# A change to a kernel

A Trainium2 kernel in Tile for eight cores. Each change is traced through the code before it is run; then its result is given, and at the end why.

## The inputs

From the reference program:

~~~python
D_MODEL = 2048
BATCH = 1
SEQ = 256
DEPTH = 1
HEAD_DIM = 64
Q_CHUNK = 128
A_CONFIGS = ((128, 1), (512, 4), (2048, 16))
N_A_GROUPS = len(A_CONFIGS)
A_HEADS_PER_GROUP = 4
A_HEADS = N_A_GROUPS * A_HEADS_PER_GROUP
A_BLOCK = 128
B_HEADS = 8
MOBA_BLOCK = 256
MOBA_TOPK = 3
C_KV_HEADS = 3
C_GROUP = 4
C_HEADS = C_KV_HEADS * C_GROUP
CMP_STRIDE = 16
CMP_LEN = 2 * CMP_STRIDE
CMP_HIDDEN = 128
SLC_BLOCK = 64
SLC_TOPN = 16
WIN = 512
FORCE_SCORE = 1e9
N_HEADS = A_HEADS + B_HEADS + C_HEADS
MIX_WIDTH = N_HEADS * HEAD_DIM
A_WIDTH = 3 * A_HEADS * HEAD_DIM
B_WIDTH = 3 * B_HEADS * HEAD_DIM
C_Q_WIDTH = C_HEADS * HEAD_DIM
C_KV_WIDTH = 6 * C_KV_HEADS * HEAD_DIM
C_GATE_WIDTH = 3 * C_HEADS
IN_WIDTH = A_WIDTH + B_WIDTH + C_Q_WIDTH + C_KV_WIDTH + C_GATE_WIDTH
D_FF = 5632
CONV_WIDTH = 3
N_BUCKETS = 32
T5_MAX_DIST = 2048
EPS = 1e-6
NEG = -1e30
Q_SCALE = HEAD_DIM ** -0.5
kernel_name = "hybrid_dilated_moba_nsa_convffn"
_drawn_inputs = setup_float32
def setup_float32(seed: int = 0) -> dict:
    key = jax.random.key(0)
    ks = jax.random.split(key, 14)
    nrm = jax.random.normal
    f32 = jnp.float32
    return {
        "x": nrm(ks[0], (BATCH, SEQ, D_MODEL), f32),
        "rel_table": 0.5 * nrm(ks[1], (N_HEADS, N_BUCKETS), f32),
        "w_in": nrm(ks[2], (DEPTH, D_MODEL, IN_WIDTH), f32) * D_MODEL ** -0.5,
        "w_out": nrm(ks[3], (DEPTH, MIX_WIDTH, D_MODEL), f32) * MIX_WIDTH ** -0.5,
        "cmp_w1": nrm(ks[4], (DEPTH, 2, CMP_LEN * HEAD_DIM, CMP_HIDDEN), f32) * (CMP_LEN * HEAD_DIM) ** -0.5,
        "cmp_w2": nrm(ks[5], (DEPTH, 2, CMP_HIDDEN, HEAD_DIM), f32) * CMP_HIDDEN ** -0.5,
        "cmp_pe": 0.5 * nrm(ks[6], (DEPTH, 2, CMP_LEN, HEAD_DIM), f32),
        "norm_attn": 1.0 + 0.05 * nrm(ks[7], (DEPTH, D_MODEL), f32),
        "norm_mlp": 1.0 + 0.05 * nrm(ks[8], (DEPTH, D_MODEL), f32),
        "w_up": nrm(ks[9], (DEPTH, D_MODEL, 2 * D_FF), f32) * D_MODEL ** -0.5,
        "conv_w": nrm(ks[10], (DEPTH, CONV_WIDTH, 2 * D_FF), f32) * CONV_WIDTH ** -0.5,
        "conv_b": 0.02 * nrm(ks[11], (DEPTH, 2 * D_FF), f32),
        "w_down": nrm(ks[12], (DEPTH, D_FF, D_MODEL), f32) * D_FF ** -0.5,
        "norm_final": 1.0 + 0.05 * nrm(ks[13], (D_MODEL,), f32),
    }
def setup_float32(seed=0):
    import zlib
    import numpy as np
    out = dict(_drawn_inputs(seed))
    spreads = {}
    factors = {'norm_attn': 3.355, 'conv_b': 3.863, 'norm_mlp': 3.653}
    for name, (base, spread) in spreads.items():
        noise = np.random.default_rng([zlib.crc32(name.encode()), seed]).standard_normal(out[name].shape)
        drawn = base * np.exp(spread * noise) if base else spread * noise
        out[name] = __import__('jax').numpy.asarray(drawn.astype(out[name].dtype))
    for name, factor in factors.items():
        out[name] = (out[name] * factor).astype(out[name].dtype)
    return out
def setup_inputs():
    return {k: jnp.asarray(v).astype(jnp.bfloat16) for k, v in setup_float32(0).items()}
~~~

## The kernel

This version passes the check below.

~~~python
import contextlib
import math
import numpy as np
from concourse import bass, mybir
from concourse.expressions import smax
F32 = mybir.dt.float32
BF = mybir.dt.bfloat16
I32 = mybir.dt.int32
AF = mybir.ActivationFunctionType
ALU = mybir.AluOpType
AX = mybir.AxisListType
GROUP = [list(range(8))]
ALL8 = ("core_a", "core_b", "hbm")
EPS = 1e-6
NEG = -1e30
def input_shard_spec():
    return {
        "rel_table": (ALL8, None),
        "w_out": (None, None, ALL8),
        "w_down": (None, None, ALL8),
        "norm_final": (ALL8,),
        "norm_mlp": (None, ALL8),
    }
def _bucket(d):
    n = np.maximum(d, 0)
    nf = np.maximum(n, 1).astype(np.float32)
    large = 16 + (np.log(nf / np.float32(16)) / np.float32(math.log(128.0)) * 16).astype(np.int32)
    return np.where(n < 16, n, np.minimum(large, 31))
def _consts():
    d = np.arange(384) - 127
    onehot = np.zeros((8, 33, 384), np.float32)
    bk = _bucket(d)
    for p in range(8):
        onehot[p, bk, np.arange(384)] = 1.0
        ok = d >= 0
        if p == 0:
            ok = ok & (d <= 128)
        elif p == 1:
            ok = ok & (d % 4 == 0)
        elif p == 2:
            ok = ok & (d % 16 == 0)
        onehot[p, 32] = np.where(ok, 0.0, NEG)
        onehot[p, :32, ~ok] = 0.0
    eye = np.eye(128, dtype=np.float32)
    bf = np.concatenate([eye, eye[::-1]], 1)
    cm = np.full((128, 2, 4, 32), NEG, np.float32)
    cm[:, :, :, 15] = -1e29
    for t in range(256):
        for n in range(15):
            if 16 * n + 31 <= t:
                cm[t % 128, t // 128, :, n] = 0.0
    bf = np.concatenate([bf, cm.reshape(128, 256)], 1)
    flags = np.zeros((8, 128, 8), np.float32)
    offs = np.zeros((8, 16), np.int32)
    for p in range(8):
        c = 1.0 if p >= 5 else 0.0
        a = 1.0 if p < 3 else 0.0
        flags[p] = [c, 1 - c, 0.5 * c, 0.5 * c, 0.5 * c + 1 - c, 0.5 * c, a, 1 - a]
        offs[p, 14:16] = [c, 1 - c]
        if p < 5:
            q, k, v = (768 * p, 768 * p + 256, 768 * p + 512) if p < 3 else tuple(
                b + 256 * (p - 3) for b in (2304, 2816, 3328))
            offs[p, :3] = [q, k, v]
        else:
            g = p - 5
            kv = [4608 + 192 * i + 64 * g for i in range(6)]
            offs[p, 0] = 3840 + 256 * g
            offs[p, 3:10] = [kv[2], kv[4], kv[0], kv[1], kv[3], kv[5], 5708 + 12 * g]
    import ml_dtypes
    b16 = ml_dtypes.bfloat16
    return onehot.astype(b16), bf.astype(b16), flags, offs
def kernel(tc, ins, outs):
    nc = tc.nc
    onehot_np, bf_np, flags_np, offs_np = _consts()
    onehot_d = nc.inline_tensor(onehot_np, "c_onehot")
    bf_d = nc.inline_tensor(bf_np, "c_bf")
    flags_d = nc.inline_tensor(flags_np, "c_flags")
    offs_d = nc.inline_tensor(offs_np, "c_offs")
    out = outs[0]
    x = ins["x"]
    pid = nc.partition_id()
    sb = tc.sbuf_pool(name="sbuf", bufs=1)
    wk = tc.sbuf_pool(name="work", bufs=3)
    pp = tc.psum_pool(name="ps", bufs=6)
    po = tc.psum_pool(name="po", bufs=1)
    with sb as S, wk as W, pp as P, po as PO, tc.manual_schedule(), contextlib.ExitStack() as ag1:
        def bank():
            return P.tile([128, 512], F32, name="bank")
        def obank(i):
            return PO.tile([128, 512], F32, name="ob%d" % i)
        last = [None]
        def tc_last():
            return last[0]
        def mm(o_, l_, r_, st_, sp_=False):
            last[0] = nc.tensor.matmul(o_, lhsT=l_, rhs=r_, start=st_, stop=sp_, skip_group_check=True)
        def warm(n, t):
            pb = bank()
            for _ in range(n):
                i_ = nc.tensor.matmul(pb[:, 0:256], lhsT=t[:, 0:128], rhs=t[:, 0:256], start=True, stop=True, skip_group_check=True)
            return i_
        x_t = S.tile([128, 2, 2048], BF, name="x_t")
        cbf = S.tile([128, 512], BF, name="cbf")
        flg = S.tile([128, 8], F32, name="flg")
        oh = S.tile([33, 384], BF, name="oh")
        relT = S.tile([33, 4], BF, name="relT")
        rows1 = S.tile([128, 128], BF, name="rows1")
        rows2 = S.tile([46, 128], BF, name="rows2")
        rowsp = S.tile([128, 128], BF, name="rowsp")
        wq = S.tile([128, 16, 256], BF, name="wq")
        wkk = S.tile([128, 16, 256], BF, name="wkk")
        wv = S.tile([128, 16, 256], BF, name="wv")
        w1 = S.tile([128, 2, 16, 128], BF, name="w1")
        mhalf = S.tile([128, 2], F32, name="mhalf")
        dum = S.tile([128, 2], F32, name="dum")
        xv = x[0].rearrange("(q p) c -> p q c", p=128)
        nc.scalar.dma_start(out=rows1[0:16, :], in_=ins["norm_attn"][0, :].rearrange("(a b) -> a b", b=128))
        nc.scalar.dma_start(out=cbf[:], in_=bf_d[:, :])
        nc.vector.memset(relT[32:33, :], 1.0)
        nc.vector.memset(mhalf[:], -0.5)
        nc.scalar.activation(dum[:], mhalf[:], AF.Exp)
        nc.vector.memset(wv[:, :, 192:256], 0.0)
        for c4 in range(4):
            nc.sync.dma_start(out=x_t[:, :, 512 * c4:512 * c4 + 512], in_=xv[:, :, 512 * c4:512 * c4 + 512])
        with nc.allow_non_contiguous_dma(reason="tiny table"):
            nc.scalar.dma_start(out=relT[0:32, :], in_=ins["rel_table"][:, :].rearrange("h b -> b h"))
        nc.scalar.dma_start(out=oh[:], in_=onehot_d[bass.ds(pid, 1), :, :].rearrange("a p f -> (a p) f"))
        nc.scalar.dma_start(out=flg[:], in_=flags_d[bass.ds(pid, 1), :, :].rearrange("a p f -> (a p) f"))
        eye = cbf[:, 0:128]
        anti = cbf[:, 128:256]
        ev_s = S.tile([128, 8, 16], F32, name="ev_s")
        ev1 = [S.tile([128, 8, 256], BF, name="ev1_%d" % i) for i in range(2)]
        cc = ag1.enter_context(tc.collective(replica_groups=GROUP, shared_outs=[ev_s[:], ev1[0][:], ev1[1][:]], sems=3))
        sm = cc.sems
        w_in = ins["w_in"][0].rearrange("(k p) c -> p k c", p=128)
        def off(v, n):
            return nc.s_assert_within(v, 0, 5796 - n, skip_runtime_bounds_check_because="linear in the core index")
        p = nc.sync.partition_id()
        over = smax(p - 3, 0)
        notA, isC = (p + 5) // 8, (p + 3) // 8
        isAB = 1 - isC
        lin = p * 768 - over * 512
        o_q = off(lin + isC * 1024, 256)
        for kq in range(2):
            nc.sync.dma_start(out=wq[:, 8 * kq:8 * kq + 8, :], in_=w_in[:, 8 * kq:8 * kq + 8, bass.ds(o_q, 256)])
        o_k, o_v = off(lin + 256 + notA * 256, 256), off(lin + 512 + notA * 512, 256)
        kvg = smax(p - 5, 0)
        kv0 = kvg * 64 + 4608
        SYNC = mybir.DependencyInfo(mybir.DependencyClass.Sync, mybir.DependencyReason.DATA)
        chain = []
        def after(dma, ins_):
            if ins_ is not None:
                tc.add_manual_dep(dma.ins, ins_.ins.name, SYNC, reason="keep the DMA queues short for the exchanges")
        def chained(dma):
            if len(chain) >= 3:
                after(dma, chain[-3])
            chain.append(dma)
        def slot(dst, s, o):
            chained(nc.sync.dma_start(out=dst[:, :, 64 * s:64 * s + 64], in_=w_in[:, :, bass.ds(off(o, 64), 64)], cond=isC))
        ab_ = []
        for dst, o in ((wkk, o_k), (wv, o_v)):
            for kq in range(2):
                ab_.append(nc.sync.dma_start(out=dst[:, 8 * kq:8 * kq + 8, :], in_=w_in[:, 8 * kq:8 * kq + 8, bass.ds(o, 256)], cond=isAB))
                if dst is wv:
                    after(ab_[-1], ab_[-3])
        for s, i in enumerate((2, 4, 0, 1)):
            slot(wkk, s, kv0 + 192 * i)
        slot(wv, 2, kvg * 12 + 5708)
        def load_w1(i):
            for k in range(2):
                chained(nc.sync.dma_start(out=w1[:, i, 8 * k:8 * k + 8], in_=ins["cmp_w1"][0, i].rearrange("(i p) h -> p i h", p=128)[:, 8 * k:8 * k + 8, :]))
        load_w1(0)
        slot(wv, 0, kv0 + 192 * 3)
        slot(wv, 1, kv0 + 192 * 5)
        load_w1(1)
        w2 = S.tile([128, 3, 64], BF, name="w2")
        nc.gpsimd.dma_start(out=rowsp[0:32, :], in_=ins["cmp_pe"][0].rearrange("a (i l) e -> (a i) (l e)", l=2))
        for i, j in enumerate((0, 0, 1)):
            nc.gpsimd.dma_start(out=w2[:, i], in_=ins["cmp_w2"][0, j])
        wo = S.tile([128, 16, 256], BF, name="wo")
        xs = S.tile([128, 2, 256], BF, name="xs")
        nf = S.tile([128, 256], BF, name="nf")
        wu = S.tile([128, 16, 1280], BF, name="wu")
        wmix = S.tile([128, 16, 2, 64], BF, name="wmix")
        w_up = ins["w_up"][0].rearrange("(s m p) c -> p m s c", p=128, m=2)
        wuv = wu[:].rearrange("p (s m) c -> p m s c", m=2)
        wd = S.tile([128, 6, 8, 256], BF, name="wd")
        def load_wu(n, gate_=None):
            m, sg, j = n // 8, n % 8 // 2, n % 2
            ss = slice(2 * sg, 2 * sg + 2)
            d_ = nc.sync.dma_start(out=wuv[:, m, ss, 640 * j:640 * j + 640], in_=w_up[:, m, ss, bass.ds(pid * 704 + 5632 * j, 640)])
            after(d_, gate_)
            return d_
        def load_mix(j):
            nc.sync.dma_start(out=wmix[:, :, j, :], in_=ins["w_up"][0].rearrange("(k p) c -> p k c", p=128)[:, :, bass.ds(pid * 704 + 5632 * j + 640, 64)])
        wdr = ins["w_down"][0].rearrange("(c r) f -> r c f", c=8)
        def load_wd():
            for b in range(6):
                n = 128 if b < 5 else 64
                nc.sync.dma_start(out=wd[0:n, b], in_=wdr[128 * b:128 * b + n])
        qz = S.tile([128, 4, 256], BF, name="qz")
        K1 = S.tile([128, 2, 256], BF, name="K1")
        K2 = S.tile([128, 256], BF, name="K2")
        vz1 = [S.tile([128, 4, 128], BF, name="vz1%d" % st) for st in range(2)]
        vz2 = [S.tile([128, 2, 128], BF, name="vz2%d" % st) for st in range(2)]
        gv4 = S.tile([128, 4, 32], BF, name="gv4")
        gk = S.tile([128, 32], BF, name="gk")
        kc2 = S.tile([128, 2, 256], BF, name="kc2")
        vcb = S.tile([128, 2, 128], BF, name="vcb")
        act = S.tile([128, 6, 256], BF, name="act")
        ubs = [S.tile([128, 2, 258], BF, name="ub%d" % i) for i in range(3)]
        onesf = S.tile([128, 128], F32, name="onesf")
        onesb = S.tile([128, 8], BF, name="onesb")
        nc.vector.memset(onesf[:], 1.0)
        nc.vector.memset(qz[:], 0.0)
        nc.vector.memset(K2[64:128, :], 0.0)
        nc.vector.memset(K1[0:64, 0, :], 0.0)
        for t_ in (kc2, vcb, gv4, gk, vz1[0], vz1[1], vz2[0], vz2[1]):
            nc.vector.memset(t_[:], 0.0)
        nc.vector.memset(onesb[:], 1.0)
        for u in ubs:
            nc.vector.memset(u[:, :, 0:2], 0.0)
        def rows_T(rows, n, name, bk=None):
            v = (bk or obank(0))[:].bitcast(BF)[:, 0:128]
            nc.tensor.transpose(v[:, 0:n], rows[0:n, :], eye[0:n, 0:n])
            t = S.tile([128, n], F32, name=name)
            nc.vector.tensor_copy(t[:], v[:, 0:n])
            return t
        g1 = rows_T(rows1, 16, "g1")
        H = S.tile([128, 4, 256], BF, name="H")
        def hankel():
            pv = obank(1)
            nc.tensor.matmul(pv[0:4, 0:384], lhsT=relT[:], rhs=oh[:], start=True, stop=True)
            vec = S.tile([4, 384], BF, name="vec")
            nc.vector.tensor_copy(vec[:], pv[0:4, 0:384])
            vap = vec[:]
            for h in range(4):
                src = vec[h:h + 1, :]
                nc.gpsimd.dma_start(out=H[:, h, :], in_=bass.AP(src.tensor, src.offset, [list(src.ap[0]), [1, 128], [1, 256]]))
        xT = S.tile([128, 16, 256], BF, name="xT")
        ssp = S.tile([128, 2, 4], F32, name="ssp")
        jk = S.tile([128, 2, 512], BF, name="sqjunk")
        for kb in range(4):
            pt = [bank(), bank()]
            v = [t[:].bitcast(BF).rearrange("p (k t) -> p k t", k=4) for t in pt]
            for k in range(4):
                for q in range(2):
                    nc.tensor.transpose(v[k % 2][:, k // 2, 128 * q:128 * q + 128], x_t[:, q, 128 * (4 * kb + k):128 * (4 * kb + k) + 128], eye)
            if kb == 2:
                hankel()
            if kb == 3:
                r2a = rows_T(rowsp, 32, "r2a", obank(0))
            for k in (0, 1, 2, 3):
                kt = 4 * kb + k
                if k % 2:
                    nc.vector.tensor_scalar(xT[:, kt, :], v[k % 2][:, k // 2, :], g1[:, kt:kt + 1], None, op0=ALU.mult)
                else:
                    nc.scalar.activation(xT[:, kt, :], v[k % 2][:, k // 2, :], AF.Copy, scale=g1[:, kt:kt + 1])
            sl = slice(512 * kb, 512 * kb + 512)
            nc.scalar.activation(jk[:, 0], x_t[:, 0, sl], AF.Square, accum_out=ssp[:, 0, kb:kb + 1])
            nc.vector.tensor_tensor_reduce(jk[:, 1], x_t[:, 1, sl], x_t[:, 1, sl], 1.0, 0.0, ALU.mult, ALU.add, ssp[:, 1, kb:kb + 1])
        def rstd_of(ssq, name, n=2):
            t = S.tile([128, n], F32, name=name + "_m")
            nc.vector.tensor_scalar(t[:], ssq, 1.0 / 2048, EPS, op0=ALU.mult, op1=ALU.add)
            r = S.tile([128, n], F32, name=name)
            nc.gpsimd.tensor_tensor(r[:], t[:], mhalf[:, 0:n], op=ALU.pow)
            return r
        def bcast_rows(r, pb, name):
            for q in range(2):
                dg = W.tile([128, 128], F32, name="diagf")
                nc.vector.tensor_scalar(dg[:], eye, r[:, q:q + 1], None, op0=ALU.mult)
                mm(pb[:, 128 * q:128 * q + 128], onesf[:], dg[:], True, True)
            t = S.tile([128, 256], F32, name=name)
            nc.scalar.activation(t[:], pb[:, 0:256], AF.Copy)
            return t
        ssq1 = S.tile([128, 2], F32, name="ssq1")
        nc.vector.tensor_reduce(ssq1[:], ssp[:], op=ALU.add, axis=AX.X)
        rstd1 = rstd_of(ssq1[:], "rstd1")
        hr1 = S.tile([128, 2], F32, name="hr1")
        nc.gpsimd.tensor_scalar(hr1[:], rstd1[:], 0.5, None, op0=ALU.mult)
        pq = [bank(), bank()]
        def projQ(m, kq):
            for kt in range(8 * kq, 8 * kq + 8):
                mm(pq[m][:, 0:256], wq[:, kt, 128 * m:128 * m + 128], xT[:, kt, :], kt == 0, kt == 15)
        projQ(0, 0)
        projQ(1, 0)
        projQ(0, 1)
        projQ(1, 1)
        rbc1 = bcast_rows(rstd1, obank(0), "rbc1")
        for m in range(2):
            for hh in range(2):
                ps_ = slice(64 * hh, 64 * hh + 64)
                nc.vector.scalar_tensor_tensor(qz[ps_, 2 * m + hh, :], in0=pq[m][ps_, 0:256], scalar=0.125, in1=rbc1[ps_, :], op0=ALU.mult, op1=ALU.mult)
        def projT(m):
            pb = bank()
            for kt in range(16):
                mm(pb[:, 0:256], wkk[:, kt, 128 * m:128 * m + 128], xT[:, kt, :], kt == 0, kt == 15)
            return pb
        T0 = S.tile([128, 256], BF, name="T0")
        T1 = S.tile([128, 256], BF, name="T1")
        T0s = S.tile([128, 256], BF, name="T0s")
        sst = S.tile([128, 16], F32, name="sst")
        stats = sst[:].rearrange("p (s q h) -> p s q h", s=2, q=2)
        st2 = S.tile([128, 2, 2, 4], F32, name="st2")
        Pall = S.tile([128, 8, 384], BF, name="Pall")
        gate = S.tile([128, 2, 4, 3], F32, name="gate")
        gdb = [S.tile([128, 2, 4], F32, name="gdb%d" % i) for i in range(2)]
        def scores(br, h):
            kk = (T0[:] if h == 0 else K1[:, h // 2, :]) if br == 0 else (T0[:] if h % 2 else K2[:])
            sp = bank()
            mm(sp[:, 128:384], qz[:, h, 128:256], kk, True)
            mm(sp[:, 0:128], qz[:, h, 0:128], kk[:, 0:128], False)
            mm(sp[:, 0:128], H[:, h, 0:128], anti, False, True)
            mm(sp[:, 256:384], H[:, h, 0:128], anti, False)
            mm(sp[:, 128:256], H[:, h, 128:256], anti, False, True)
            return sp
        def softmax(br, h, sp):
            nm, dn = (stats[:, 0], stats[:, 1]) if br == 0 else (st2[:, 0], st2[:, 1])
            for q, sl in ((0, slice(0, 128)), (1, slice(128, 384))):
                nc.vector.reduce_max(nm[:, q, h:h + 1], sp[:, sl], axis=AX.X, negate=True)
            for q, sl in ((0, slice(0, 128)), (1, slice(128, 384))):
                nc.scalar.activation(Pall[:, 4 * br + h, sl], sp[:, sl], AF.Exp, bias=nm[:, q, h:h + 1], accum_out=dn[:, q, h:h + 1])
        pb = projT(0)
        nc.vector.tensor_tensor(T0[:], pb[:, 0:256], rbc1[:], op=ALU.mult)
        s00, s11, s13 = scores(0, 0), scores(1, 1), scores(1, 3)
        nc.scalar.activation(K2[0:64, :], T0[64:128, :], AF.Copy)
        nc.vector.tensor_scalar(T0s[64:128, :], T0[0:64, :], flg[0:64, 0:1], None, op0=ALU.mult)
        nc.vector.scalar_tensor_tensor(K1[64:128, 0, :], in0=T0[64:128, :], scalar=flg[64:128, 1:2], in1=T0s[64:128, :], op0=ALU.mult, op1=ALU.add)
        s01, s10 = scores(0, 1), scores(1, 0)
        softmax(0, 0, s00)
        nc.vector.tensor_scalar(T0s[0:64, :], T0[0:64, :], flg[0:64, 0:1], None, op0=ALU.mult)
        softmax(0, 1, s01)
        pb = projT(1)
        softmax(1, 1, s11)
        softmax(1, 3, s13)
        softmax(1, 0, s10)
        nc.vector.tensor_tensor(T1[:], pb[:, 0:256], rbc1[:], op=ALU.mult)
        nc.vector.scalar_tensor_tensor(K1[:, 1, :], in0=T1[:], scalar=flg[:, 1:2], in1=T0s[:], op0=ALU.mult, op1=ALU.add)
        for half, i in ((0, 0), (1, 0), (0, 1), (1, 1)):
            n = 256 - half
            nc.gpsimd.tensor_copy(kc2[64 * half:64 * half + 64, i, 0:n], T1[64 * i:64 * i + 64, half:256])
        kcp = S.tile([128, 2, 16, 16], BF, name="kcp")
        for i in range(2):
            base = kc2[:, i, :]
            src = bass.AP(base.tensor, base.offset, [list(base.ap[0]), [2, 16], [16, 15]])
            nc.gpsimd.tensor_tensor(kcp[:, i, :, 0:15], src, r2a[:, 16 * i:16 * i + 16].unsqueeze(2).broadcast_to([128, 16, 15]), op=ALU.add)
        pvb = [obank(0), obank(1)]
        def projG(st):
            for kt in range(16):
                mm(pvb[st][:, 128:256], xT[:, kt, 128 * st:128 * st + 128], wv[:, kt, 128:256], kt == 0, kt == 15)
        projG(0)
        s02, s03, s12 = scores(0, 2), scores(0, 3), scores(1, 2)
        softmax(0, 2, s02)
        softmax(0, 3, s03)
        cc.remote_dma_broadcast_einops(ev_s[:], sst[:], remote_sem=sm[0], repeat="R p f -> S p R f")
        softmax(1, 2, s12)
        projG(1)
        V4 = [S.tile([128, 256], BF, name="V4%d" % st) for st in range(2)]
        PTall = S.tile([128, 2, 2048], BF, name="x_t")[:].rearrange("p a b -> p (a b)")[:, 0:3072].rearrange("p (u c) -> p u c", u=8)
        def scale_d(br, h, e):
            D = W.tile([128, 2, 128], BF, name="D" if e is nc.vector else "Dp")
            for q in range(2):
                e.tensor_scalar(D[:, q], eye, gdb[br][:, q, h:h + 1], None, op0=ALU.mult)
            return D
        def turn(br, h, D):
            tp = bank()
            for b in range(3):
                mm(tp[:, 128 * b:128 * b + 128], Pall[:, 4 * br + h, 128 * b:128 * b + 128], D[:, min(b, 1)], b == 0, True)
            nc.scalar.activation(PTall[:, 4 * br + h], tp[:, 0:384], AF.Copy)
        def projV(st):
            for kt in range(16):
                mm(pvb[st][:, 0:128], xT[:, kt, 128 * st:128 * st + 128], wv[:, kt, 0:128], kt == 0, kt == 15)
            nc.scalar.activation(V4[st][:], pvb[st][:, 0:256], AF.Copy, scale=rstd1[:, st:st + 1])
            o2 = vz2[st][:, 0, :]
            nc.gpsimd.tensor_copy(bass.AP(o2.tensor, o2.offset, [list(o2.ap[0]), [192, 2], [1, 64]]),
                                  V4[st][:, 64:128].unsqueeze(1).broadcast_to([128, 2, 64]))
        def spread(st):
            v0 = W.tile([128, 64], BF, name="v0")
            nc.vector.tensor_scalar(v0[:], V4[st][:, 0:64], flg[:, 0:1], None, op0=ALU.mult)
            for par in range(2):
                o1 = vz1[st][:, par, 64 * par:64 * par + 64]
                nc.vector.scalar_tensor_tensor(bass.AP(o1.tensor, o1.offset, [list(o1.ap[0]), [256, 2], [1, 64]]),
                                               in0=V4[st][:].rearrange("p (a b e) -> p b a e", a=2, b=2)[:, par], scalar=flg[:, 1:2],
                                               in1=v0[:].unsqueeze(1).broadcast_to([128, 2, 64]), op0=ALU.mult, op1=ALU.add)
        hsq = S.tile([128, 2, 15], F32, name="hsq")
        hth = S.tile([128, 2, 15], F32, name="hth")
        def hidden(i):
            hp = bank()
            for j in range(16):
                mm(hp[:, 0:15], w1[:, i, j, :], kcp[:, i, j, 0:15], j == 0, j == 15)
            nc.scalar.activation(hsq[:, i], hp[:, 0:15], AF.Square)
            return hp[:, 0:15]
        def gelu1(i, hv):
            nc.vector.tensor_scalar(hsq[:, i], hsq[:, i], 0.044715, 1.0, op0=ALU.mult, op1=ALU.add)
        def gelu2(i, hv):
            nc.vector.tensor_tensor(hsq[:, i], hv, hsq[:, i], op=ALU.mult)
            nc.scalar.activation(hth[:, i], hsq[:, i], AF.Tanh, scale=0.7978845608028654)
        hk = hidden(0)
        th = [S.tile([128, 12], F32, name="th%d" % st) for st in range(2)]
        for st in range(2):
            nc.scalar.activation(th[st][:], pvb[st][:, 180:192], AF.Tanh, scale=hr1[:, st:st + 1])
        gelu1(0, hk)
        nc.vector.reciprocal(gdb[1][:], st2[:, 1])
        nc.vector.reciprocal(gdb[0][:], stats[:, 1])
        gelu2(0, hk)
        for st in range(2):
            nc.vector.scalar_tensor_tensor(
                gate[:, st], in0=th[st][:].rearrange("p (h b) -> p h b", h=4), scalar=flg[:, 2:3],
                in1=flg[:, 3:6].unsqueeze(1).broadcast_to([128, 4, 3]), op0=ALU.mult, op1=ALU.add)
        nc.vector.tensor_tensor(gdb[1][:], gdb[1][:], gate[:, :, :, 2], op=ALU.mult)
        nc.vector.tensor_tensor(gdb[0][:], gdb[0][:], gate[:, :, :, 1], op=ALU.mult)
        nc.vector.scalar_tensor_tensor(gk[:, 0:15], in0=hth[:, 0], scalar=1.0, in1=hk, op0=ALU.add, op1=ALU.mult)
        d13, d03 = scale_d(1, 3, nc.gpsimd), scale_d(0, 3, nc.gpsimd)
        d10 = scale_d(1, 0, nc.vector)
        projV(0)
        kp = bank()
        mm(kp[:, 0:32], w2[:, 0:2, :].rearrange("p a e -> p (a e)"), gk[:], True, True)
        sc = bank()
        mm(sc[:, 0:256], eye, cbf[:, 256:512], True)
        kc = S.tile([128, 32], BF, name="kc")
        nc.vector.tensor_scalar(kc[:], kp[:, 0:32], 0.5, None, op0=ALU.mult)
        turn(1, 0, d10)
        d11 = scale_d(1, 1, nc.vector)
        for q in range(2):
            for h in range(4):
                o_ = 128 * q + 32 * h
                mm(sc[:, o_:o_ + 32], qz[:, h, 128 * q:128 * q + 128], kc[:], False, True)
        projV(1)
        turn(1, 1, d11)
        scv = sc[:, 0:256].rearrange("p (g n) -> p g n", n=32)
        mc = S.tile([128, 8], F32, name="mc")
        nc.vector.tensor_reduce(mc[:], scv, op=ALU.max, axis=AX.X)
        d12 = scale_d(1, 2, nc.vector)
        pc = S.tile([128, 8, 32], F32, name="pc")
        nc.vector.tensor_tensor(pc[:], scv, mc[:].unsqueeze(2).broadcast_to([128, 8, 32]), op=ALU.subtract)
        nc.scalar.activation(pc[:], pc[:], AF.Exp)
        d00 = scale_d(0, 0, nc.vector)
        turn(1, 2, d12)
        hw = hidden(1)
        turn(0, 0, d00)
        gelu1(1, hw)
        dc = S.tile([128, 8], F32, name="dc")
        nc.vector.tensor_reduce(dc[:], pc[:], op=ALU.add, axis=AX.X)
        gelu2(1, hw)
        d01 = scale_d(0, 1, nc.vector)
        nc.vector.reciprocal(dc[:], dc[:])
        nc.vector.scalar_tensor_tensor(gv4[:, :, 0:15], in0=hth[:, 1].unsqueeze(1).broadcast_to([128, 4, 15]), scalar=1.0,
                                       in1=hw.unsqueeze(1).broadcast_to([128, 4, 15]), op0=ALU.add, op1=ALU.mult)
        turn(0, 1, d01)
        mm(kp[:, 64:128], gv4[:].rearrange("p a e -> p (a e)"), w2[:, 2, :], True, True)
        turn(1, 3, d13)
        dcv = dc[:].rearrange("p (q h) -> p q h", q=2)
        nc.vector.tensor_tensor(dcv, dcv, gate[:, :, :, 0], op=ALU.mult)
        d02 = scale_d(0, 2, nc.vector)
        pcn = S.tile([128, 8, 32], BF, name="pcn")
        nc.vector.tensor_tensor(pcn[:], pc[:], dc[:].unsqueeze(2).broadcast_to([128, 8, 32]), op=ALU.mult)
        spread(0)
        cc.wait_inc(sm[0], 16, acquire=[ev_s[:]])
        nM = S.tile([128, 8], F32, name="nM")
        nc.vector.tensor_reduce(nM[:], ev_s[:, 0:3, 0:8].rearrange("p g n -> p n g"), op=ALU.min, axis=AX.X)
        for h in range(4):
            nc.scalar.activation(vcb[32 * h:32 * h + 32, h // 2, 64 * (h % 2):64 * (h % 2) + 64], kp[32 * h:32 * h + 32, 64:128], AF.Copy, scale=0.5)
        za = S.tile([128, 4, 8], F32, name="za")
        nc.vector.tensor_tensor(za[:, 3], sst[:, 0:8], nM[:], op=ALU.subtract)
        nc.vector.tensor_tensor(za[:, 0:3], ev_s[:, 0:3, 0:8], nM[:].unsqueeze(1).broadcast_to([128, 3, 8]), op=ALU.subtract)
        nc.vector.tensor_scalar(za[:, 3], za[:, 3], 0.0, None, op0=ALU.max)
        nc.scalar.activation(za[:], za[:], AF.Exp, scale=-1.0)
        turn(0, 2, d02)
        turn(0, 3, d03)
        spread(1)
        ct = bank()
        cv = ct[:].bitcast(BF)
        for q in range(2):
            nc.tensor.transpose(cv[:, 128 * q:128 * q + 128], pcn[:, 4 * q:4 * q + 4, :].rearrange("p h n -> p (h n)"), eye)
        nc.vector.tensor_tensor(za[:, 0:3], za[:, 0:3], ev_s[:, 0:3, 8:16], op=ALU.mult)
        nc.vector.tensor_tensor(za[:, 3], za[:, 3], sst[:, 8:16], op=ALU.mult)
        zs = S.tile([128, 8], F32, name="zs")
        nc.vector.tensor_reduce(zs[:], za[:, 0:3].rearrange("p g n -> p n g"), op=ALU.add, axis=AX.X)
        pcT = S.tile([128, 256], BF, name="pcT")
        nc.vector.tensor_copy(pcT[:], cv[:, 0:256])
        nc.vector.reciprocal(zs[:], zs[:])
        nc.vector.scalar_tensor_tensor(za[:, 3], in0=za[:, 3], scalar=flg[:, 6:7], in1=zs[:], op0=ALU.mult, op1=ALU.mult)
        alx = S.tile([128, 8, 64], BF, name="alx")
        nc.vector.tensor_scalar(alx[:], za[:, 3].unsqueeze(2).broadcast_to([128, 8, 64]), flg[:, 7:8], None, op0=ALU.add)
        ab = bank()
        alT = S.tile([128, 2, 256], F32, name="alT")
        def spread_alpha():
            for q in range(2):
                for pr in range(2):
                    mm(ab[:, 256 * pr + 128 * q:256 * pr + 128 * q + 128], alx[:, 4 * q + 2 * pr:4 * q + 2 * pr + 2, :].rearrange("p a e -> p (a e)"), eye, q == 0 and pr == 0, True)
            nc.scalar.activation(alT[:], ab[:].rearrange("p (a t) -> p a t", a=2), AF.Copy)
        for k in range(2):
            chained(nc.sync.dma_start(out=wo[:, 8 * k:8 * k + 8, :], in_=ins["w_out"][0].rearrange("(k p) c -> p k c", p=128)[:, 8 * k:8 * k + 8, :]))
        chained(nc.sync.dma_start(out=xs[:], in_=x[0, :, bass.ds(pid * 256, 256)].rearrange("(q p) c -> p q c", p=128)))
        for n in range(5):
            chained(load_wu(n))
        nc.sync.dma_start(out=rows2[0:2, :], in_=ins["norm_mlp"][0, :].rearrange("(a b) -> a b", b=128))
        cw, cb = ins["conv_w"], ins["conv_b"]
        for base, off_ in ((2, 0), (22, 5632)):
            for j in range(4):
                src = cw[0, j:j + 1] if j < 3 else cb[0:1]
                nc.sync.dma_start(out=rows2[base + 5 * j:base + 5 * j + 5, :],
                                    in_=src[:, bass.ds(pid * 704 + off_, 640)].rearrange("o (r c) -> (o r) c", c=128))
            half = 0 if off_ == 0 else 64
            nc.sync.dma_start(out=rows2[42:45, half:half + 64], in_=cw[0, :, bass.ds(pid * 704 + off_ + 640, 64)])
            nc.sync.dma_start(out=rows2[45:46, half:half + 64], in_=cb[0:1, bass.ds(pid * 704 + off_ + 640, 64)])
        nfs = ins["norm_final"][:]
        nc.sync.dma_start(out=nf[:], in_=bass.AP(nfs.tensor, nfs.offset, [[0, 128], [1, 256]]))
        pays = [S.tile([128, 256], BF, name="pay%d" % i) for i in range(2)]
        os_ = [bank(), bank()]
        for pr in range(2):
            o_ = os_[pr]
            n = 0
            for h in (2 * pr, 2 * pr + 1):
                for br in (1, 0):
                    u = 4 * br + h
                    vzz = [vz2[st][:, h % 2, :] if br else vz1[st][:, h, :] for st in range(2)]
                    mm(o_[:, 0:256], vzz[0], PTall[:, u, 0:256], n == 0)
                    mm(o_[:, 128:256], vzz[1], PTall[:, u, 256:384], False)
                    n += 1
            mm(o_[:, 0:256], vcb[:, pr, :], pcT[:], False, True)
            if pr == 0:
                spread_alpha()
            nc.vector.tensor_tensor(pays[pr][:], o_[:, 0:256], alT[:, pr, :], op=ALU.mult)
            cc.remote_dma_broadcast_einops(ev1[pr][:], pays[pr][:], remote_sem=sm[1 + pr], repeat="R p f -> S p R f")
        warm(2, pays[1])
        g_ = warm(6, pays[1])
        for n in range(5, 8):
            load_wu(n, g_)
        ob = [bank(), bank()]
        for m in range(2):
            for q in range(2):
                mm(ob[m][:, 128 * q:128 * q + 128], xs[:, q, 128 * m:128 * m + 128], eye, q == 0)
        r2T = rows_T(rows2, 46, "r2T", obank(1))
        for pr in range(2):
            cc.wait_inc(sm[1 + pr], 16, acquire=[ev1[pr][:]])
        ag1.close()
        late = contextlib.ExitStack()
        ev2 = [S.tile([128, 8, 256], BF, name="ev2_%d" % i) for i in range(2)]
        ev_q = S.tile([128, 8, 2], F32, name="ev_q")
        x2T = S.tile([128, 2, 256], BF, name="x2T")
        sq2 = S.tile([128, 2, 256], BF, name="sq2")
        x2r = S.tile([128, 2, 256], BF, name="x2r")
        pq2 = S.tile([128, 2], F32, name="pq2")
        p2s = [S.tile([128, 256], BF, name="p2_%d" % m) for m in range(2)]
        with tc.collective(replica_groups=GROUP, shared_outs=[ev_q[:], ev2[0][:], ev2[1][:]], sems=3) as cc:
            sm = cc.sems
            def evac(m):
                nc.vector.tensor_scalar(p2s[m][:], ob[m][:, 0:256], r2T[:, m:m + 1], None, op0=ALU.mult)
                cc.remote_dma_broadcast_einops(ev2[m][:], p2s[m][:], remote_sem=sm[m], repeat="R p f -> S p R f")
                nc.scalar.activation(sq2[:, m], ob[m][:, 0:256], AF.Square)
                nc.scalar.activation(x2T[:, m], ob[m][:, 0:256], AF.Copy)
            for pr in range(2):
                for m in range(2):
                    for s in range(8):
                        mm(ob[m][:, 0:256], wo[:, 2 * s + pr, 128 * m:128 * m + 128], ev1[pr][:, s, :], False, s == 7 and pr == 1)
                    if pr:
                        evac(m)
            sp2 = obank(0)
            for q in range(2):
                for m in range(2):
                    mm(sp2[:, 8 * q:8 * q + 8], sq2[:, m, 128 * q:128 * q + 128], onesb[:], m == 0, m == 1)
            nc.vector.tensor_copy(pq2[:], sp2[:, 0:16].rearrange("p (q o) -> p q o", q=2)[:, :, 0])
            cc.remote_dma_broadcast_einops(ev_q[:], pq2[:], remote_sem=sm[2], repeat="R p f -> S p R f")
            xb = obank(1)
            xbv = xb[:].bitcast(BF)[:, 0:512].rearrange("p (q f) -> p q f", q=2)
            for q in range(2):
                for m in range(2):
                    nc.tensor.transpose(xbv[:, q, 128 * m:128 * m + 128], x2T[:, m, 128 * q:128 * q + 128], eye)
            nc.scalar.activation(x2r[:], xbv, AF.Copy)
            warm(3, p2s[1])
            for i in range(2):
                cc.wait_inc(sm[i], 16, acquire=[ev2[i][:]])
            cc.wait_inc(sm[2], 16, acquire=[ev_q[:]])
        nc.scalar.activation(dum[:], mhalf[:], AF.Silu)
        eva = [S.tile([128, 16, 256], BF, name=n) for n in ("wq", "wkk", "wv")]
        ea = [eva[b // 2][:, 8 * (b % 2):8 * (b % 2) + 8, :] for b in range(6)]
        ea[5] = eva[2][0:64, 8:16, :]
        ev3 = [S.tile([128, 8, 256], BF, name="ev1_%d" % q) for q in range(2)]
        evr = [S.tile([128, 8, 1], F32, name="evr%d" % q) for q in range(2)]
        cc = late.enter_context(tc.collective(replica_groups=GROUP, shared_outs=ea + [t[:] for t in ev3 + evr], sems=7))
        sm = cc.sems
        cw_col = lambda kind, j, i: (2 + 5 * j + i) if kind == 0 else ((22 + 5 * j + i) if kind == 1 else 42 + j)
        def wu_l(kt, b, j):
            if b == 5:
                return wmix[:, kt, :, :].rearrange("p j c -> p (j c)")
            return wu[:, kt, 640 * j + 128 * b:640 * j + 128 * b + 128]
        rb2 = []
        def rstd2_bc():
            ssq2 = S.tile([128, 2], F32, name="ssq2")
            nc.vector.tensor_reduce(ssq2[:], ev_q[:].rearrange("p s q -> p q s"), op=ALU.add, axis=AX.X)
            rb2.append(rstd_of(ssq2[:], "rstd2"))
            rb2.append(bcast_rows(rb2[0], obank(0), "rbc2"))
        ub_ps = [bank() for _ in range(6)]
        for sg in range(4):
            for b in range(5):
                for j in range(2):
                    for s in (2 * sg, 2 * sg + 1):
                        mm(ub_ps[b][:, 256 * j:256 * j + 256], wu_l(2 * s, b, j), ev2[0][:, s, :], j == 0 and s == 0)
                if sg == 0 and b == 0:
                    for n in range(8, 16):
                        load_wu(n, tc_last() if n == 8 else None)
                    load_mix(0)
                    load_mix(1)
                    load_wd()
                if sg == 0 and b == 2:
                    rstd2_bc()
        state = {}
        def finish(b):
            us, accs, ms = state.pop(b)
            nj = len(accs)
            col = lambda j, t: r2T[:, cw_col(j if b < 5 else 2, t, b):cw_col(j if b < 5 else 2, t, b) + 1]
            for j in range(nj):
                if j == 0:
                    (nc.gpsimd if b < 4 else nc.vector).tensor_tensor(accs[j][:], ms[:], accs[j][:], op=ALU.add)
                else:
                    nc.vector.scalar_tensor_tensor(accs[j][:], in0=us[:, j, 1:257], scalar=col(j, 1), in1=accs[j][:], op0=ALU.mult, op1=ALU.add)
            for j in reversed(range(nj)):
                nc.vector.scalar_tensor_tensor(accs[j][:], in0=us[:, j, 0:256], scalar=col(j, 2), in1=accs[j][:], op0=ALU.mult, op1=ALU.add)
            sg = W.tile([128, 256], BF, name="sg")
            if b < 5:
                nc.scalar.activation(sg[:], accs[1][:], AF.Silu)
                nc.gpsimd.tensor_tensor(act[:, b, :], sg[:], accs[0][:], op=ALU.mult)
                cc.remote_dma_broadcast_einops(ea[b], act[:, b, :], remote_sem=sm[b // 3], repeat="R p f -> S p R f")
            else:
                nc.scalar.activation(sg[0:64, :], accs[0][64:128, :], AF.Silu)
                nc.vector.tensor_tensor(act[0:64, 5, :], sg[0:64, :], accs[0][0:64, :], op=ALU.mult)
                cc.remote_dma_broadcast_einops(ea[5], act[0:64, 5, :], remote_sem=sm[2], repeat="R p f -> S p R f")
        for b in range(6):
            nj = 2 if b < 5 else 1
            for j in range(nj):
                if b == 5:
                    for s in range(8):
                        mm(ub_ps[b][:, 0:256], wu_l(2 * s, b, 0), ev2[0][:, s, :], s == 0)
                for s in range(8):
                    mm(ub_ps[b][:, 256 * j:256 * j + 256], wu_l(2 * s + 1, b, j), ev2[1][:, s, :], False, s == 7)
            ub = ubs[b % 3]
            nc.vector.tensor_tensor(ub[:, 0:nj, 2:258], ub_ps[b][:].rearrange("p (j t) -> p j t", j=2)[:, 0:nj], rb2[1][:].unsqueeze(1).broadcast_to([128, nj, 256]), op=ALU.mult)
            accs = []
            for j in range(nj):
                a_ = W.tile([128, 256], BF, name="acc%d" % j)
                c = [r2T[:, i:i + 1] for i in (cw_col(j if b < 5 else 2, t, b) for t in range(4))]
                nc.scalar.activation(a_[:], ub[:, j, 2:258], AF.Identity, scale=c[0], bias=c[3])
                accs.append(a_)
                if j == 0:
                    ms = W.tile([128, 256], BF, name="ms")
                    nc.scalar.activation(ms[:], ub[:, 0, 1:257], AF.Copy, scale=c[1])
            state[b] = (ub, accs, ms)
            if b:
                finish(b - 1)
        finish(5)
        oap = out[0].rearrange("(q p) (c f) -> q p c f", q=2, c=8)
        ys = [bank(), bank()]
        def down(q, b):
            if b == 0:
                mm(ys[q][:, 0:256], eye, x2r[:, q, :], True)
            n = 128 if b < 5 else 64
            for s in range(8):
                mm(ys[q][:, 0:256], ea[b][:, s, 128 * q:128 * q + 128], wd[0:n, b, s, :], False, b == 5 and s == 7)
        ss3 = [S.tile([128, 1], F32, name="ss3_%d" % q) for q in range(2)]
        fin = [S.tile([128, 256], BF, name="fin%d" % q) for q in range(2)]
        def tail(q):
            jk3 = W.tile([128, 256], BF, name="sg")
            nc.scalar.activation(jk3[:], ys[q][:, 0:256], AF.Square, accum_out=ss3[q][:])
            cc.remote_dma_broadcast_einops(evr[q][:], ss3[q][:], remote_sem=sm[3 + q], repeat="R p f -> S p R f")
            nc.vector.tensor_tensor(fin[q][:], ys[q][:, 0:256], nf[:], op=ALU.mult)
            cc.remote_dma_broadcast_einops(ev3[q][:], fin[q][:], remote_sem=sm[5 + q], repeat="R p f -> S p R f")
        def store(q):
            cc.wait_inc(sm[3 + q], 16, acquire=[evr[q][:]])
            s3 = S.tile([128, 1], F32, name="s3_%d" % q)
            nc.vector.tensor_reduce(s3[:], evr[q][:].rearrange("p s o -> p (s o)"), op=ALU.add, axis=AX.X)
            r = rstd_of(s3[:], "rstd3_%d" % q, 1)
            cc.wait_inc(sm[5 + q], 16, acquire=[ev3[q][:]])
            o_ = S.tile([128, 8, 256], BF, name="ev2_%d" % q)
            for e, lo, hi in ((1, 6, 8), (0, 0, 3), (0, 3, 6)):
                if e:
                    nc.scalar.activation(o_[:, lo:hi, :], ev3[q][:, lo:hi, :], AF.Copy, scale=r[:, 0:1])
                else:
                    nc.vector.tensor_scalar(o_[:, lo:hi, :], ev3[q][:, lo:hi, :], r[:, 0:1], None, op0=ALU.mult)
            for lo, hi in ((0, 3), (3, 6), (6, 8)):
                nc.sync.dma_start(out=oap[q][:, lo:hi, :], in_=o_[:, lo:hi, :])
        cc.wait_inc(sm[0], 48, acquire=ea[0:3])
        for b in range(3):
            down(0, b)
        down(1, 0)
        down(1, 1)
        cc.wait_inc(sm[1], 32, acquire=ea[3:5])
        down(0, 3)
        down(0, 4)
        cc.wait_inc(sm[2], 16, acquire=[ea[5]])
        down(0, 5)
        tail(0)
        for b in range(2, 6):
            down(1, b)
        store(0)
        tail(1)
        store(1)
        late.close()
~~~

## The check

Each version is built for the chip and then run in the instruction-level simulator with its race detector on. The run must end, and the outputs must be finite and agree with the reference within bounds. A version can fail by a data race, a semaphore race, a deadlock, NaN or inf, wrong values, a read of memory that it has not written, or a refusal by the build. The simulator fills memory that was never written with NaN and refuses most reads of bytes that still belong to an earlier tile. Tile gives a tile its slot at its first write; tiles of one tag take their slots in the order in which the code first writes them, while other ready work may be reordered; a deadlock over slots is found when the kernel is built. The race detector takes semaphore waits and drains, with what follows from them, as order. Queue order serves between TensorE's matmuls and transposes, except in the row-tile case below; on another engine it does not order a compute instruction's write after an earlier compute instruction's read, whatever the distance. It also counts as data races, when nothing orders them, two engines on one PSUM bank and 32-partition quadrant, reads included; two matmuls from different row tiles of one tiling mode into one bank and quadrant; and two Pool instructions in which different Q7 cores both read or both write the same 16 partitions, the cores being counted from each operand's start partition. A wait on an engine's compute instruction covers its earlier compute instructions. Most reads of SBUF or PSUM bytes last written under another tensor's name are refused, padding included.

## Change 1, to the kernel above

~~~diff
--- before.py
+++ after.py
@@ -277,6 +277,17 @@
         rstd1 = rstd_of(ssq1[:], "rstd1")
         hr1 = S.tile([128, 2], F32, name="hr1")
         nc.gpsimd.tensor_scalar(hr1[:], rstd1[:], 0.5, None, op0=ALU.mult)
+        nc.gpsimd.dma_start(out=rows2[0:2, :], in_=ins["norm_mlp"][0, :].rearrange("(a b) -> a b", b=128))
+        pidg = nc.gpsimd.partition_id()
+        cw, cb = ins["conv_w"], ins["conv_b"]
+        for base, off_ in ((2, 0), (22, 5632)):
+            for j in range(4):
+                src = cw[0, j:j + 1] if j < 3 else cb[0:1]
+                nc.gpsimd.dma_start(out=rows2[base + 5 * j:base + 5 * j + 5, :],
+                                    in_=src[:, bass.ds(pidg * 704 + off_, 640)].rearrange("o (r c) -> (o r) c", c=128))
+            half = 0 if off_ == 0 else 64
+            nc.gpsimd.dma_start(out=rows2[42:45, half:half + 64], in_=cw[0, :, bass.ds(pidg * 704 + off_ + 640, 64)])
+            nc.gpsimd.dma_start(out=rows2[45:46, half:half + 64], in_=cb[0:1, bass.ds(pidg * 704 + off_ + 640, 64)])
         pq = [bank(), bank()]
         def projQ(m, kq):
             for kt in range(8 * kq, 8 * kq + 8):
@@ -434,75 +445,66 @@
         nc.vector.tensor_tensor(pc[:], scv, mc[:].unsqueeze(2).broadcast_to([128, 8, 32]), op=ALU.subtract)
         nc.scalar.activation(pc[:], pc[:], AF.Exp)
         d00 = scale_d(0, 0, nc.vector)
+        d02 = scale_d(0, 2, nc.gpsimd)
         turn(1, 2, d12)
         hw = hidden(1)
+        d01 = scale_d(0, 1, nc.vector)
         turn(0, 0, d00)
+        turn(0, 1, d01)
+        spread(0)
         gelu1(1, hw)
-        dc = S.tile([128, 8], F32, name="dc")
-        nc.vector.tensor_reduce(dc[:], pc[:], op=ALU.add, axis=AX.X)
-        gelu2(1, hw)
-        d01 = scale_d(0, 1, nc.vector)
-        nc.vector.reciprocal(dc[:], dc[:])
-        nc.vector.scalar_tensor_tensor(gv4[:, :, 0:15], in0=hth[:, 1].unsqueeze(1).broadcast_to([128, 4, 15]), scalar=1.0,
-                                       in1=hw.unsqueeze(1).broadcast_to([128, 4, 15]), op0=ALU.add, op1=ALU.mult)
-        turn(0, 1, d01)
-        mm(kp[:, 64:128], gv4[:].rearrange("p a e -> p (a e)"), w2[:, 2, :], True, True)
-        turn(1, 3, d13)
-        dcv = dc[:].rearrange("p (q h) -> p q h", q=2)
-        nc.vector.tensor_tensor(dcv, dcv, gate[:, :, :, 0], op=ALU.mult)
-        d02 = scale_d(0, 2, nc.vector)
-        pcn = S.tile([128, 8, 32], BF, name="pcn")
-        nc.vector.tensor_tensor(pcn[:], pc[:], dc[:].unsqueeze(2).broadcast_to([128, 8, 32]), op=ALU.mult)
-        spread(0)
         cc.wait_inc(sm[0], 16, acquire=[ev_s[:]])
         nM = S.tile([128, 8], F32, name="nM")
         nc.vector.tensor_reduce(nM[:], ev_s[:, 0:3, 0:8].rearrange("p g n -> p n g"), op=ALU.min, axis=AX.X)
-        for h in range(4):
-            nc.scalar.activation(vcb[32 * h:32 * h + 32, h // 2, 64 * (h % 2):64 * (h % 2) + 64], kp[32 * h:32 * h + 32, 64:128], AF.Copy, scale=0.5)
+        dc = S.tile([128, 8], F32, name="dc")
+        nc.vector.tensor_reduce(dc[:], pc[:], op=ALU.add, axis=AX.X)
         za = S.tile([128, 4, 8], F32, name="za")
         nc.vector.tensor_tensor(za[:, 3], sst[:, 0:8], nM[:], op=ALU.subtract)
         nc.vector.tensor_tensor(za[:, 0:3], ev_s[:, 0:3, 0:8], nM[:].unsqueeze(1).broadcast_to([128, 3, 8]), op=ALU.subtract)
         nc.vector.tensor_scalar(za[:, 3], za[:, 3], 0.0, None, op0=ALU.max)
+        gelu2(1, hw)
         nc.scalar.activation(za[:], za[:], AF.Exp, scale=-1.0)
+        nc.vector.reciprocal(dc[:], dc[:])
+        turn(1, 3, d13)
+        spread(1)
+        dcv = dc[:].rearrange("p (q h) -> p q h", q=2)
+        nc.vector.tensor_tensor(dcv, dcv, gate[:, :, :, 0], op=ALU.mult)
+        nc.vector.scalar_tensor_tensor(gv4[:, :, 0:15], in0=hth[:, 1].unsqueeze(1).broadcast_to([128, 4, 15]), scalar=1.0,
+                                       in1=hw.unsqueeze(1).broadcast_to([128, 4, 15]), op0=ALU.add, op1=ALU.mult)
+        nc.vector.tensor_tensor(za[:, 0:3], za[:, 0:3], ev_s[:, 0:3, 8:16], op=ALU.mult)
+        nc.vector.tensor_tensor(za[:, 3], za[:, 3], sst[:, 8:16], op=ALU.mult)
+        turn(0, 3, d03)
+        mm(kp[:, 64:128], gv4[:].rearrange("p a e -> p (a e)"), w2[:, 2, :], True, True)
         turn(0, 2, d02)
-        turn(0, 3, d03)
-        spread(1)
+        pcn = S.tile([128, 8, 32], BF, name="pcn")
+        nc.gpsimd.tensor_tensor(pcn[:], pc[:], dc[:].unsqueeze(2).broadcast_to([128, 8, 32]), op=ALU.mult)
+        for h in range(4):
+            nc.scalar.activation(vcb[32 * h:32 * h + 32, h // 2, 64 * (h % 2):64 * (h % 2) + 64], kp[32 * h:32 * h + 32, 64:128], AF.Copy, scale=0.5)
+        zs = S.tile([128, 8], F32, name="zs")
+        nc.vector.tensor_reduce(zs[:], za[:, 0:3].rearrange("p g n -> p n g"), op=ALU.add, axis=AX.X)
         ct = bank()
         cv = ct[:].bitcast(BF)
-        for q in range(2):
-            nc.tensor.transpose(cv[:, 128 * q:128 * q + 128], pcn[:, 4 * q:4 * q + 4, :].rearrange("p h n -> p (h n)"), eye)
-        nc.vector.tensor_tensor(za[:, 0:3], za[:, 0:3], ev_s[:, 0:3, 8:16], op=ALU.mult)
-        nc.vector.tensor_tensor(za[:, 3], za[:, 3], sst[:, 8:16], op=ALU.mult)
-        zs = S.tile([128, 8], F32, name="zs")
-        nc.vector.tensor_reduce(zs[:], za[:, 0:3].rearrange("p g n -> p n g"), op=ALU.add, axis=AX.X)
         pcT = S.tile([128, 256], BF, name="pcT")
-        nc.vector.tensor_copy(pcT[:], cv[:, 0:256])
         nc.vector.reciprocal(zs[:], zs[:])
         nc.vector.scalar_tensor_tensor(za[:, 3], in0=za[:, 3], scalar=flg[:, 6:7], in1=zs[:], op0=ALU.mult, op1=ALU.mult)
-        alx = S.tile([128, 8, 64], BF, name="alx")
-        nc.vector.tensor_scalar(alx[:], za[:, 3].unsqueeze(2).broadcast_to([128, 8, 64]), flg[:, 7:8], None, op0=ALU.add)
+        alx = S.tile([128, 8], BF, name="alx")
+        nc.vector.tensor_scalar(alx[:], za[:, 3], flg[:, 7:8], None, op0=ALU.add)
         ab = bank()
         alT = S.tile([128, 2, 256], F32, name="alT")
-        def spread_alpha():
+        def before_end():
             for q in range(2):
-                for pr in range(2):
-                    mm(ab[:, 256 * pr + 128 * q:256 * pr + 128 * q + 128], alx[:, 4 * q + 2 * pr:4 * q + 2 * pr + 2, :].rearrange("p a e -> p (a e)"), eye, q == 0 and pr == 0, True)
+                nc.tensor.transpose(cv[:, 128 * q:128 * q + 128], pcn[:, 4 * q:4 * q + 4, :].rearrange("p h n -> p (h n)"), eye)
+            nc.vector.tensor_copy(pcT[:], cv[:, 0:256])
+            for q in range(2):
+                for h in range(4):
+                    ps_ = slice(64 * (h % 2), 64 * (h % 2) + 64)
+                    mm(ab[ps_, 256 * (h // 2) + 128 * q:256 * (h // 2) + 128 * q + 128], alx[:, 4 * q + h:4 * q + h + 1].broadcast_to([128, 64]), eye, q == 0 and h == 0, True)
             nc.scalar.activation(alT[:], ab[:].rearrange("p (a t) -> p a t", a=2), AF.Copy)
         for k in range(2):
             chained(nc.sync.dma_start(out=wo[:, 8 * k:8 * k + 8, :], in_=ins["w_out"][0].rearrange("(k p) c -> p k c", p=128)[:, 8 * k:8 * k + 8, :]))
         chained(nc.sync.dma_start(out=xs[:], in_=x[0, :, bass.ds(pid * 256, 256)].rearrange("(q p) c -> p q c", p=128)))
         for n in range(5):
             chained(load_wu(n))
-        nc.sync.dma_start(out=rows2[0:2, :], in_=ins["norm_mlp"][0, :].rearrange("(a b) -> a b", b=128))
-        cw, cb = ins["conv_w"], ins["conv_b"]
-        for base, off_ in ((2, 0), (22, 5632)):
-            for j in range(4):
-                src = cw[0, j:j + 1] if j < 3 else cb[0:1]
-                nc.sync.dma_start(out=rows2[base + 5 * j:base + 5 * j + 5, :],
-                                    in_=src[:, bass.ds(pid * 704 + off_, 640)].rearrange("o (r c) -> (o r) c", c=128))
-            half = 0 if off_ == 0 else 64
-            nc.sync.dma_start(out=rows2[42:45, half:half + 64], in_=cw[0, :, bass.ds(pid * 704 + off_ + 640, 64)])
-            nc.sync.dma_start(out=rows2[45:46, half:half + 64], in_=cb[0:1, bass.ds(pid * 704 + off_ + 640, 64)])
         nfs = ins["norm_final"][:]
         nc.sync.dma_start(out=nf[:], in_=bass.AP(nfs.tensor, nfs.offset, [[0, 128], [1, 256]]))
         pays = [S.tile([128, 256], BF, name="pay%d" % i) for i in range(2)]
@@ -517,9 +519,9 @@
                     mm(o_[:, 0:256], vzz[0], PTall[:, u, 0:256], n == 0)
                     mm(o_[:, 128:256], vzz[1], PTall[:, u, 256:384], False)
                     n += 1
+            if pr == 0:
+                before_end()
             mm(o_[:, 0:256], vcb[:, pr, :], pcT[:], False, True)
-            if pr == 0:
-                spread_alpha()
             nc.vector.tensor_tensor(pays[pr][:], o_[:, 0:256], alT[:, pr, :], op=ALU.mult)
             cc.remote_dma_broadcast_einops(ev1[pr][:], pays[pr][:], remote_sem=sm[1 + pr], repeat="R p f -> S p R f")
         warm(2, pays[1])
~~~

### Trace

1. Hunks, in order.
 - (a) The eleven `rows2` loads move from `nc.sync` to `nc.gpsimd`, ahead of `projQ`, indexed by `pidg`; the `cw, cb` names move with them.
 - (b) `d02` moves to Pool (tag `Dp`). `d01` is written before `turn(0, 0, d00)`. `turn(0,1)` and `spread(0)` move up.
 - (c) The `sm[0]` wait, the `nM`/`za` work, `dc`, `gelu2`, `gv4` and `spread(1)` are reordered. The turns now go (1,3), (0,3), (0,2). `pcn` moves to Pool.
 - (d) The `ct` transposes, the `pcT` copy and the `ab` matmuls move into `before_end`, run after the eight `os_[0]` matmuls and before `vcb @ pcT`.
 - (e) `alx` shrinks from [128, 8, 64] to [128, 8]. The four 128-row `ab` matmuls become eight 64-row ones, with start flag `q == 0 and h == 0`.

2. `rows2`: is everything written before `rows_T(rows2, 46, ...)`? Rows 0:2 come from `norm_mlp`. Base 2 gives 2:7, 7:12, 12:17, 17:22 and base 22 gives 22:27 to 37:42. Rows 42:45 and 45:46 get both 64-column halves, so all 46 rows are covered. The largest index is 7*704 + 5632 + 640 + 64 = 11264, the width of `w_up` and the conv tensors. The loads carry no cast and no transpose, and the Trainium skill lists plain copies as permitted from the GpSimd queue. The consumer is `nc.tensor.transpose` in `rows_T`, a tracked read of the same tile. The loads carried no `after` links, so no wait goes with the removed block. Closed.

3. Tag `Dp`, three slots: `d13`, `d03`, and now `d02` is the third, so none is reused. Tag `D`: the order is d10, d11, d12, d00, d01. `d00` takes a slot once `turn(1, 0, d10)` has read it, and `d01` takes one after `turn(1, 1, d11)`. Both turns come earlier in the code, so no cycle forms.

4. Pool's `pcn`: `pc`, `dc` and `pcn` are all in SBUF at partition 0, so each Q7 core keeps its own 16 partitions. `pc` comes from the ScalarE Exp and `dc` from the VectorE multiply by `gate`, both earlier and tracked. `d02` on Pool reads `eye` and `gdb[0]`, again from SBUF. No PSUM operand reaches Pool.

5. The `sm[0]` wait: does an increment now depend on something behind the wait? `cc.remote_dma_broadcast_einops(ev_s[:], sst[:], ...)` is issued long before, after `softmax(0, 3, s03)`. Every core sends without needing another core's data, and the acquired readers `nM` and `za` follow the wait. Moving the wait up adds no cycle. `hth` for `gv4` is still preceded by `gelu2(1, hw)`, and `hw`'s bank lives until `gv4`.

6. Banks, tag `bank`, six slots. Around the turns `kp` and `hw` stay live, `sc` ends at the `pc` subtraction, and each `tp` ends at its copy. `kp` ends at the `vcb` activations, before `os_[0]` is first written. First writes then run t13, t03, t02, os_[0], `ct`, `ab`, os_[1]. At most four of the last group live together. No slot deadlock follows.

7. `before_end` operands: `ct` is written by two bf16 transposes and read by `pcT`, which precedes `mm(o_..., pcT)`. The `alx` stationary is a column broadcast to [128, 64], with K = 128 and M = 64. Output starts are partitions 0 and 64, legal column tiles. All eight use the full row range, so two row tiles never meet in a bank.

8. The start flags on `ab`, trip by trip:
 - q=0, h=0: partitions 0:64, columns 0:128, start True.
 - q=0, h=1: partitions 64:128, columns 0:128, start False.
 - q=0, h=2: partitions 0:64, columns 256:384, start False.
 - q=0, h=3: partitions 64:128, columns 256:384, start False.
 - q=1, h=0..3: columns 128:256 and 384:512, start False throughout.

 Question: are the written-bits of partitions 64:128 clear at h=1? The Trainium skill's PSUM page says a first matmul clears bits over the whole 2 KiB bank but only on the 32-partition quadrants it writes. Here that is quadrants 0 and 1. Quadrants 2 and 3 get no start in any of the eight trips. In the old code the first matmul wrote all 128 partitions, so its single start was enough.

9. What do quadrants 2 and 3 hold? `ab` gets a recycled bank. If a `turn` used it last, `mm(tp[...], b == 0, True)` left bits set on columns 0:384 for all 128 partitions. If `kp`, the last start left columns 64:128 set. If `hw`, columns 0:15. Each overlaps the columns of h=1. Matmuls without start then add alpha onto old scores or hidden values. One escape exists: a bank last used by 2-byte transposes has its bits cleared, and `ct` is such a bank. `ab` could take that slot only if `ct` were already released and picked over the other free ones. With t13, t03, t02 and `kp` gone earlier, at least two other slots are free, so the escape looks unlikely; the printed lines do not fix the choice.

10. Consequence: `alT` is a copy of `ab`, and `pays[pr] = o_ * alT`. Partitions 64:128 are heads 1 and 3, so their payloads are scaled by alpha plus a stale finite number. These go through `w_out` to the output. The copy reads only bytes `ab` itself wrote, so a refused read there is not implied. The accumulation itself touches stale bytes; whether the simulator counts that as a read is not shown. Old contents are finite matmul results, so NaN is not expected.

11. Weighing: queues, slots, the wait order and the Pool operands all close. The fault is `q == 0 and h == 0`, which leaves the upper two quadrants of `ab` without a clearing matmul. It shows on nearly every slot choice, as finite wrong alphas for the odd heads. The forecast is wrong values, with a refused stale accumulation as the lesser alternative.

Verdict before the run: it gives wrong values (chance of passing: 12 in 100).

### Result

The version read memory that it had not written, or went out of bounds.

~~~text
concourse.bass_interp.WorkerFailure: Worker process crashed during simulation: 1 (exit code 1), 2 (exit code 1), 3 (exit code 1), 4 (exit code 1), 5 (exit code 1), 6 (exit code 1), 7 (exit code 1), 8 (exit code 1)
Worker 1 raised RuntimeError: Attempt to read data for psum tensor bank_752 (id: 40) accessed memory that's potentially conflicting with
- bank_727 (line 88, id: 37)
(The other workers' errors are in this exception's `raised`, and on stderr.)
~~~

## Trying a fix

Step 8 found it: in `before_end`, quadrants 2 and 3 of `ab` get no start. `bank_752` is likely `ab` and `bank_727` likely the slot's earlier tile, whose written-bits make h=1 accumulate. The first matmul on each half must clear; h=1 does so for partitions 64:128.

~~~diff
--- before.py
+++ after.py
@@ -499,5 +499,5 @@
                 for h in range(4):
                     ps_ = slice(64 * (h % 2), 64 * (h % 2) + 64)
-                    mm(ab[ps_, 256 * (h // 2) + 128 * q:256 * (h // 2) + 128 * q + 128], alx[:, 4 * q + h:4 * q + h + 1].broadcast_to([128, 64]), eye, q == 0 and h == 0, True)
+                    mm(ab[ps_, 256 * (h // 2) + 128 * q:256 * (h // 2) + 128 * q + 128], alx[:, 4 * q + h:4 * q + h + 1].broadcast_to([128, 64]), eye, q == 0 and h < 2, True)
             nc.scalar.activation(alT[:], ab[:].rearrange("p (a t) -> p a t", a=2), AF.Copy)
         for k in range(2):
~~~

With starts at h=0 and h=1 of q=0, all four quadrants are cleared before their other columns are written, so the remaining six matmuls overwrite. The second start clears bits, not the data of h=0, and no region of `ab` accumulates. The eight outputs cover all 512 columns on both halves. Banks and slots are unchanged. What remains is a fault hidden behind the crash, in the reordered block or the moved `rows2` loads; none is visible. Chance of passing: 90 in 100.

The patched version passed the check.

The pass confirms that the start at h=1 is a sufficient repair under the simulator's rules; the patched version was not run on a chip. It cures the fault: a flag is corrected, no order is added and no part of the change is given up. The moved `rows2` loads and the reordered turns passed together with it, and no run tested them alone.

## Why change 1 failed

The Trainium skill's PSUM page gives the rule: a starting matmul clears written-bits over the whole 2 KiB bank, but only on the 32-partition quadrants that it writes. Before the change one 128-row matmul started all four quadrants. A chip would be harmed too: where stale bits are set it adds alpha to old data and raises no error (not run on a chip).

The trace in hindsight. Steps 8 and 9 found the flag and the quadrants correctly. Step 10 is right that the copy reads only bytes that `ab` itself wrote; it went wrong in leaving the accumulation's read as "not shown". The stated check already said that the simulator "refuses most reads of bytes that still belong to an earlier tile". A matmul without start onto set bits adds to the old value, so it reads it, at h=1, before any wrong alpha can leave the core. Step 11 then ranked a refused accumulation second.

Step 1 miscounts: the moved block issues thirteen `rows2` loads, one for `norm_mlp` and six for each of the two bases, and not eleven; nothing rests on it. Counting the tiles of both PSUM pools from 1 in the order of their `tile()` calls makes `ab` number 40 and the tile of `turn(0, 3, d03)` number 37, which fits the ids in the message and the first candidate in step 9, a `turn` bank.

To carry over. When one full-height matmul is split into column tiles, check that every 32-partition quadrant is covered by a start before any other matmul writes there, unless the region was zeroed first. One start serves all the quadrants that it writes. Unless the new tile has written the region first, a non-starting matmul onto bits that an earlier tile left set is a read of the slot's old tile, which this simulator refuses before any values are compared.
